# A change to a kernel

A Trainium2 kernel in raw Bass. Each change is traced through the code before it is run; then its result is given, and at the end why.

## The inputs

From the reference program:

~~~python
D_MODEL = 1024
BATCH = 1
SEQ = 256
DEPTH = 1
DEC_BATCH = 1
DEC_SEQ = 1024
PAST_LEN = 128
D_MIX = D_MODEL
POOL_WIDTH = D_MIX // 2
POOL_WINDOWS = (2, 4, 8, 16)
POOL_GROUP = POOL_WIDTH // len(POOL_WINDOWS)
MLSTM_WIDTH = D_MIX - POOL_WIDTH
MLSTM_HEADS = 4
MLSTM_HEAD_DIM = MLSTM_WIDTH // MLSTM_HEADS
CHUNK = 128
N_GATE_COLS = 4 * MLSTM_HEADS
OFF_POOL = 0
OFF_Q = OFF_POOL + POOL_WIDTH
OFF_K = OFF_Q + MLSTM_WIDTH
OFF_V = OFF_K + MLSTM_WIDTH
OFF_O = OFF_V + MLSTM_WIDTH
OFF_G = OFF_O + MLSTM_WIDTH
P_IN = OFF_G + N_GATE_COLS
N_GROUPS = 4
EXPERTS_PER_GROUP = 8
N_EXPERTS = N_GROUPS * EXPERTS_PER_GROUP
TOP_K_INNER = 2
D_EXPERT = D_MODEL // 2
MOE_BLOCK = 128
EPS = 1e-6
kernel_name = "hymba_pool_mlstm_hmoe_encoder"
_drawn_inputs = setup_inputs
def setup_inputs(seed: int = 0) -> dict:
    key = jax.random.key(seed)
    ks = jax.random.split(key, 20)
    f32 = jnp.float32
    nrm = lambda k, shape, s: jax.random.normal(k, shape, f32) * s
    H = MLSTM_HEADS
    i_bias = nrm(ks[6], (DEPTH, 2 * H), 0.1)
    f_bias = jnp.tile(jnp.linspace(3.0, 6.0, H, dtype=f32), 2)[None, :] + nrm(ks[7], (DEPTH, 2 * H), 0.1)
    return {
        "x_prompt": nrm(ks[0], (BATCH, SEQ, D_MODEL), 1.0),
        "x_sample": nrm(ks[1], (DEC_BATCH, DEC_SEQ, D_MODEL), 1.0),
        "norm1_g": 1.0 + nrm(ks[2], (DEPTH, D_MODEL), 0.05),
        "w_in": nrm(ks[3], (DEPTH, D_MODEL, P_IN), D_MODEL ** -0.5),
        "pool_w": nrm(ks[4], (DEPTH, len(POOL_WINDOWS), POOL_GROUP, POOL_GROUP), POOL_GROUP ** -0.5),
        "pool_scale": 1.0 + nrm(ks[5], (DEPTH, POOL_WIDTH), 0.1),
        "gate_b": jnp.concatenate([i_bias, f_bias], axis=-1),
        "head_norm_g": 1.0 + nrm(ks[8], (DEPTH, MLSTM_WIDTH), 0.05),
        "w_out": nrm(ks[9], (DEPTH, D_MIX, D_MODEL), D_MIX ** -0.5),
        "norm2_g": 1.0 + nrm(ks[10], (DEPTH, D_MODEL), 0.05),
        "router_group_w": nrm(ks[11], (DEPTH, D_MODEL, N_GROUPS), D_MODEL ** -0.5),
        "router_group_b": nrm(ks[12], (DEPTH, N_GROUPS), 0.01),
        "router_expert_w": nrm(ks[13], (DEPTH, D_MODEL, N_GROUPS, EXPERTS_PER_GROUP), D_MODEL ** -0.5),
        "router_expert_b": nrm(ks[14], (DEPTH, N_GROUPS, EXPERTS_PER_GROUP), 0.01),
        "expert_w_gate": nrm(ks[15], (DEPTH, N_EXPERTS, D_MODEL, D_EXPERT), D_MODEL ** -0.5),
        "expert_w_up": nrm(ks[16], (DEPTH, N_EXPERTS, D_MODEL, D_EXPERT), D_MODEL ** -0.5),
        "expert_w_down": nrm(ks[17], (DEPTH, N_EXPERTS, D_EXPERT, D_MODEL), D_EXPERT ** -0.5),
        "final_norm_g": 1.0 + nrm(ks[18], (D_MODEL,), 0.05),
    }
def setup_inputs(seed=0):
    import zlib
    import numpy as np
    out = dict(_drawn_inputs(seed))
    spreads = {}
    factors = {'router_group_b': 3.399, 'router_expert_b': 3.554}
    for name, (base, spread) in spreads.items():
        noise = np.random.default_rng([zlib.crc32(name.encode()), seed]).standard_normal(out[name].shape)
        drawn = base * np.exp(spread * noise) if base else spread * noise
        out[name] = __import__('jax').numpy.asarray(drawn.astype(out[name].dtype))
    for name, factor in factors.items():
        out[name] = (out[name] * factor).astype(out[name].dtype)
    return out
~~~

## The kernel

This version passes the check below. Parts that the changes do not touch are left out, as marked.

~~~python
from contextlib import ExitStack
import numpy as np
import concourse.bass as bass
from concourse import mybir
F32 = mybir.dt.float32
F32R = mybir.dt.float32r
BF16 = mybir.dt.bfloat16
I32 = mybir.dt.int32
ALU = mybir.AluOpType
ACT = mybir.ActivationFunctionType
AX = mybir.AxisListType
P = 128
KB = 1024
EPS = 1e-6
MASKED = -1e30
def build(nc, x_prompt, x_sample, norm1_g, w_in, pool_w, pool_scale, gate_b, head_norm_g, w_out,
# ... lines 17 to 20 left out
    T = S0 + S1
    NT = T // P
    C0 = S0 // P
    KD = D // P
    NG = pool_w.shape[1]
    WINDOWS = (2, 4, 8, 16)
    H = head_norm_g.shape[1] // P
# ... lines 28 to 30 left out
    E = GR * EPG
    F = expert_w_gate.shape[3]
    KF = F // P
    NL = GR + E
# ... lines 35 to 37 left out
    xn2_dram = nc.dram_tensor("xn2_scratch", (T, D), F32).ap()
    y_dram = nc.dram_tensor("expert_rows", (2 * T + P, D), F32).ap()
    list_dram = nc.dram_tensor("row_lists", (E * CAP, 1), I32).ap()
    pooled_dram = nc.dram_tensor("pooledT", (PW, T), F32).ap()
    ogate_dram = nc.dram_tensor("ogateT", (MW, T), F32).ap()
    def tokens(t, a, b):
        return (a[0, t * P:(t + 1) * P, :] if t < C0 else b[0, (t - C0) * P:(t - C0 + 1) * P, :])
    base = (nc.sbuf_base + 63) // 64 * 64
    top = [base]
    def at(name, off, shape, dt):
        return nc.alloc_sbuf_tensor_at(name, shape, dt, offset=off)
    def const(name, shape, dt=F32):
        size = int(np.prod(shape[1:])) * (2 if dt == BF16 else 4)
        off = top[0]
        top[0] += (size + 31) // 32 * 32
        return at(name, off, shape, dt)
    ident = const("ident", [P, P])
    identb = const("identb", [P, P], BF16)
    maskb = const("maskb", [P, 2, P], BF16)
# ... lines 57 to 63 stand in the diff
    hgain = const("hgain", [P, H])
    gbias = const("gbias", [64, 2])
    rw = const("rw", [P, KD, NL])
    rbias = const("rbias", [P, NL])
    ramp_i = const("ramp_i", [P, EPG + E], I32)
    ramp = const("ramp", [P, EPG])
    ebase = const("ebase", [P, E])
# ... lines 71 to 82 stand in the diff
    mlast = const("mlast", [64, NT])
    rgs = const("rgs", [P, NT, GR])
    rd21 = const("rd21", [P, NT])
    wts = const("wts", [P, 4, NT])
    chosen = const("chosen", [P, NT, E], BF16)
    half_steps = const("half_steps", [1, 4], I32)
    R0 = (top[0] + 63) // 64 * 64
    X0 = R0
    xT_hi = at("xT_hi", X0, [P, KD, T], F32R)
    xT_lo = at("xT_lo", X0 + 40 * KB, [P, KD, T], F32R)
    W0 = X0 + 80 * KB
    w_hi = at("w_hi", W0, [P, 4, KD, P], F32R)
    w_lo = at("w_lo", W0 + 16 * KB, [P, 4, KD, P], F32R)
    w_st = at("w_st", W0 + 32 * KB, [P, 2, KD, P], F32)
    Q0 = W0 + 40 * KB
    qT = at("qT", Q0, [P, H, T], F32)
    kT = at("kT", Q0 + 20 * KB, [P, H, T], F32)
    v = at("v", Q0 + 40 * KB, [P, NT, H, P + 1], F32)
# ... lines 101 to 107 left out
    xn = at("xn", A0 + 12 * KB, [P, 2, D], F32)
    g1_b = at("g1_b", A0 + 20 * KB, [P, D], F32)
    junk = at("junk", A0 + 24 * KB, [P, D], F32)
    g_i, g_f, g_e, g_b, g_m = (at(n, A0 + 5 * KB * i, [64, T], F32)
                               for i, n in enumerate(("g_i", "g_f", "g_e", "g_b", "g_m")))
    V0 = Q0 + 40 * KB + 4 * NT * H * (P + 1)
    ev = at("ev", V0, [P, 4, 512], F32)
    END = V0 + 8 * KB
    assert END <= nc.sbuf_usable_end, (END, nc.sbuf_usable_end, R0)
    h_fb = at("h_fb", X0, [P, 2, NT, MW], F32)
    wo_hi = at("wo_hi", X0 + 40 * KB, [P, KD, D], F32R)
    state = at("state", X0 + 72 * KB, [P, 2, H, P + 1], F32)
    dn = at("dn", X0 + 77 * KB, [P, 2, 2], F32)
    rdn = at("rdn", X0 + 77 * KB + 64, [P, 2, 2], F32)
    wo_lo = at("wo_lo", W0, [P, KD, D], F32R)
# ... lines 123 to 129 stand in the diff
        c_off[0] += (int(np.prod(shape[1:])) * 4 + 31) // 32 * 32
        return at(name, off, shape, dt)
    mixf = cbuf("mixf", [P, 2, KD, P])
    mix_hi = cbuf("mix_hi", [P, 2, KD, P], F32R)
    mix_lo = cbuf("mix_lo", [P, 2, KD, P], F32R)
    xn2T = cbuf("xn2T", [P, KD, P])
    x1 = at("x1", END - 4 * NT * D, [P, NT, D], F32)
    g2_b = at("g2_b", X0 + 72 * KB, [P, D], F32)
    og = at("og", X0 + 76 * KB, [P, 2, H, P], F32)
    xn2 = at("xn2", W0 + 32 * KB, [P, 2, D], F32)
    sq_c = at("sq_c", X0 + 36 * KB, [P, D], F32)
    assert c_off[0] <= END - 4 * NT * D
    m_off = [X0]
# ... lines 143 to 163 left out
    gf_b = at("gf_b", X0, [P, D], F32)
    f_y = at("f_y", X0 + 4 * KB, [P, NT, 2, D], F32)
    f_sq = at("f_sq", X0 + (4 + 8 * NT) * KB, [P, D], F32)
    psum = nc.alloc_psum_tensor("psum", [P, 8, 512], F32)
# ... lines 168 to 170 left out
    with ctx:
        ctx.enter_context(nc.allow_non_contiguous_dma(reason="one word to a partition"))
        def sem(name):
            return ctx.enter_context(nc.semaphore(name))
        consts_in, g1_in, list_set = sem("consts_in"), sem("g1_in"), sem("list_set")
        x_load = [sem(f"x_load{i}") for i in range(3)]
        w_load = [sem(f"w_load{i}") for i in range(2)]
        ev_out = [sem(f"ev_out{i}") for i in range(4)]
        pool_step, consts_done, bias_zero, edges_done, gate_slot_zero = (
            sem(n) for n in ("pool_step", "consts_done", "bias_zero", "edges_done", "gate_slot_zero"))
        sq_done, root_done, xn_done, xt_ready, xhi_done, xlo_done = (
            sem(n) for n in ("sq_done", "root_done", "xn_done", "xt_ready", "xhi_done", "xlo_done"))
# ... lines 183 to 193 stand in the diff
        g2_in = sem("g2_in")
        xc_in = [sem(f"xc_in{i}") for i in range(2)]
        hsum_done, hss_done, hroot_done, hrecip_done, hn_done, hT_ready, mixf_done, mixhi_done, mixlo_done = (
            sem(n) for n in ("hsum_done", "hss_done", "hroot_done", "hrecip_done", "hn_done", "hT_ready", "mixf_done",
                             "mixhi_done", "mixlo_done"))
        out_ready, x1_done, x1root_done, xn2_done, xn2T_ready, xn2T_done, logits_ready, logits_taken = (
            sem(n) for n in ("out_ready", "x1_done", "x1root_done", "xn2_done", "xn2T_ready", "xn2T_done", "logits_ready",
                             "logits_taken"))
        xn2_out = [sem(f"xn2_out{i}") for i in range(2)]
        list_out = [sem(f"list_out{i}") for i in range(2)]
        chosen_done, rank_ready, slots_done, count_ready, rounds_done, wexp_done, wts_done = (
            sem(n) for n in ("chosen_done", "rank_ready", "slots_done", "count_ready", "rounds_done", "wexp_done",
                             "wts_done"))
        e_load = [sem(f"e_load{i}") for i in range(NST)]
        row_load = [sem(f"row_load{i}") for i in range(2)]
        gx_load = [sem(f"gx_load{i}") for i in range(2)]
        ehi_done, elo_done, piece_used, row_done, rows_copied, ext_ready, exhi_done, exlo_done = (
            sem(n) for n in ("ehi_done", "elo_done", "piece_used", "row_done", "rows_copied",
                             "ext_ready", "exhi_done", "exlo_done"))
        sg_done, h_ready, ht_ready, hthi_done, htlo_done, y_left, y_right, y_out, row_step = (
            sem(n) for n in ("sg_done", "h_ready", "ht_ready", "hthi_done", "htlo_done", "y_left", "y_right", "y_out",
                             "row_step"))
        f_in = [sem(f"f_in{i}") for i in range(NT)]
        f_out, gf_in, f_sum, f_root, f_done = sem("f_out"), sem("gf_in"), sem("f_sum"), sem("f_root"), sem("f_done")
        pool_past = sem("pool_past")
        dve_step, act_step = sem("dve_step"), sem("act_step")
        block = ctx.enter_context(nc.Block())
        U, G, O, K, Q, VV = 0, NG, NG + 1, NG + 1 + H, NG + 1 + 2 * H, NG + 1 + 3 * H
        NSL = VV + H
# ... lines 223 to 229 stand in the diff
                proj += [(kind, first + c, s) for c in range(count)]
                if kind == "o" and s < 2:
                    mixer_after[len(proj) - 1] = (2 * s, 2 * s + 1)
        NPROJ = len(proj)
        last_use = {m: n + 1 for n, (_, m, _) in enumerate(proj)}
        def act_results(n):
            return sum(kind in "ukq" for kind, _, _ in proj[:n])
# ... lines 237 to 249 left out
        for n, (kind, m, s) in enumerate(proj):
# ... lines 251 to 259 left out
        NU = 4 * NT
        def unit(n):
            step, pair, d = n // 4, n // 2 % 2, n % 2
# ... lines 263 to 269 left out
        def wait(eng, s, value):
            if not isinstance(value, int) or value >= 1:
                eng.wait_ge(s, value)
# ... lines 273 to 286 left out
        def _(sp):
            def slice_in(m):
                if m >= 2:
                    sp.wait_ge(wlo_done, m - 1)
                if m == G:
                    sp.wait_ge(gate_slot_zero, 1)
                    for blk in range(4):
                        c = GATES + H * blk
                        sp.dma_start(w_st[:, m % 2, :, 32 * blk:32 * blk + H],
                                     w_in[0, :, c:c + H].rearrange("(p k) n -> p k n", k=KD)).then_inc(w_load[m % 2], 16)
# ... lines 297 to 311 left out
            ):
                sp.dma_start(dst, src).then_inc(consts_in, 16)
            sp.wait_ge(bias_zero, 1)
            for d in range(2):
                for kind in range(2):
                    c = kind * 2 * H + d * H
                    sp.dma_start(gbias[32 * d:32 * d + H, kind:kind + 1],
                                 gate_b[0:1, c:c + H].rearrange("a h -> h a")).then_inc(consts_in, 16)
# ... lines 320 to 330 left out
            sp.wait_ge(h_done, NU)
            sp.wait_ge(state_done, NU)
            sp.dma_start(g2_b[:, :], norm2_g[0:1, :].broadcast_to([P, D])).then_inc(g2_in, 16)
# ... lines 334 to 341 left out
            def piece_in(piece, src, d2):
                number, slot, _, _ = piece
                wait(sp, elo_done, number - NST + 1)
                dst = e_st[:, slot, :, :]
                sp.dma_start(dst if d2 else dst.rearrange("p a n -> p (a n)"), src).then_inc(e_load[slot], 16)
# ... lines 347 to 371 left out
            last = 2 * n_half - 1
# ... lines 373 to 375 left out
            sp.dma_start(gf_b[:, :], final_norm_g.rearrange("(a d) -> a d", a=1).broadcast_to([P, D])).then_inc(gf_in, 16)
            for t in range(NT):
                for k in range(2):
                    sp.dma_start(f_y[:, t, k, :], y_dram[k * T + t * P:k * T + (t + 1) * P, :]).then_inc(f_in[t], 16)
# ... lines 380 to 384 left out
        def _(pool):
# ... lines 386 to 389 left out
            for t in range(3):
                x_in_tile(t)
                if t == 0:
                    pool.dma_start(g1_b[:, :], norm1_g[0:1, :].broadcast_to([P, D])).then_inc(g1_in, 16)
            pool.memset(gbias[:, :], 0.0).then_inc(bias_zero, 1)
            pool.memset(ident[:, :], 0.0).then_inc(pool_step, 1)
            pool.memset(epsc[:, :], EPS).then_inc(consts_done, 1)
            pool.memset(onec[:, :], 1.0).then_inc(consts_done, 1)
            pool.wait_ge(pool_step, 1)
            pool.affine_select(out=ident[:, :], in_=ident[:, :], compare_op=ALU.not_equal, fill=1.0, base=0,
                               pattern=[[-1, P]], channel_multiplier=1).then_inc(consts_done, 1)
            for t in range(3, NT):
                x_in_tile(t)
            pool.memset(zero_row[:, :], 0.0).then_inc(consts_done, 1)
            pool.memset(onesb[:, :], 1.0).then_inc(consts_done, 1)
            for tile, value in ((identb[:, :], 0.0), (maskb[:, :, :], 0.0), (laterb[:, :], 1.0), (sel[:, :, :], 0.0),
                                (edge[:, :, :], 1.0)):
                pool.memset(tile, value).then_inc(pool_step, 1)
            pool.wait_ge(pool_step, 6)
            pool.affine_select(out=identb[:, :], in_=identb[:, :], compare_op=ALU.not_equal, fill=1.0, base=0,
                               pattern=[[-1, P]], channel_multiplier=1).then_inc(consts_done, 1)
            for d, sign in enumerate((1, -1)):
                pool.affine_select(out=maskb[:, d, :], in_=maskb[:, d, :], compare_op=ALU.is_ge, fill=MASKED, base=0,
# ... lines 413 to 422 stand in the diff
                for j in range(w // 2 - 1):
                    pool.memset(edge[:, g, 15 - j:16 - j], w / (j + 1 + w // 2)).then_inc(edges_done, 1)
            pool.iota(rowval[:, :, :], pattern=[[T, 2], [P, NT]], base=0, channel_multiplier=1).then_inc(consts_done, 1)
            pool.iota(sentinel[:, :], pattern=[[0, E * CAP // 80 // P], [1, P]], base=2 * T,
                      channel_multiplier=0).then_inc(pool_step, 1)
            pool.iota(ramp_i[:, 0:EPG], pattern=[[-1, EPG]], base=EPG, channel_multiplier=0).then_inc(pool_step, 1)
            pool.iota(ramp_i[:, EPG:EPG + E], pattern=[[CAP, E]], base=0, channel_multiplier=0).then_inc(pool_step, 1)
            pool.wait_ge(pool_step, 9)
            pool.tensor_copy(ramp[:, :], ramp_i[:, 0:EPG]).then_inc(consts_done, 1)
            pool.tensor_copy(ebase[:, :], ramp_i[:, EPG:EPG + E]).then_inc(consts_done, 1)
            pool.dma_start(list_dram.rearrange("(q n) a -> q (n a)", q=80), sentinel[:, :]).then_inc(list_set, 16)
            for i, (kind, c, s) in enumerate(ring):
                a, n = SEGS[s]
                dram = ogate_dram if kind == "o" else pooled_dram
                pool.wait_ge(ev_full, i + 1)
                pool.dma_start(dram[c * P:(c + 1) * P, a:a + n], ev[:, i % 4, 0:n]).then_inc(ev_out[i % 4], 16)
            pool.wait_ge(list_set, 16)
            for t in order:
                pool.wait_ge(h_done, complete_after(t))
                pool.tensor_tensor(h_fb[:, 0, t, :], h_fb[:, 0, t, :], h_fb[:, 1, t, :], ALU.add).then_inc(hsum_done, 1)
# ... lines 443 to 448 left out
            for i, t in enumerate(order):
# ... lines 450 to 458 left out
            def list_in(i, b):
                wait(pool, rows_copied, i - 1)
                wait(pool, ext_ready, i - 1)
# ... lines 462 to 493 left out
            rows_out(2 * n_half - 1, 1)
        @block.tensor
        def _(pe):
            def product3(out, a, b, start, stop):
                (a_hi, a_lo), (b_hi, b_lo) = a, b
                pe.matmul(out, a_hi, b_hi, start=start, stop=False)
                pe.matmul(out, a_hi, b_lo, start=False, stop=False)
                return pe.matmul(out, a_lo, b_hi, start=False, stop=stop)
            def x_transposes(t):
                pe.wait_ge(xn_done, t + 1)
                if t >= 2:
                    pe.wait_ge(xlo_done, t - 1)
                for k in range(KD):
                    last = pe.transpose(psum[:, 4 + 2 * (t % 2) + k // 4, (k % 4) * P:(k % 4 + 1) * P],
                                        xn[:, t % 2, k:D:KD], ident[:, :])
                last.then_inc(xt_ready, 1)
            pe.wait_ge(consts_done, 3)
            for t in range(4):
                x_transposes(t)
            def mix_pooled(g):
                pe.wait_ge(pooled, g + 1)
                for s in range(len(SEGS)):
# ... lines 516 to 521 left out
                    for col, seq, m in parts:
                        first = pos[seq] + a + col - (S0 if seq else 0)
                        last = pe.matmul(out[:, col:col + m], wpool[:, g, :], u_ext[:, g, first:first + m],
                                         start=True, stop=True)
                    last.then_inc(mixer_ready, 1)
            pe.wait_ge(consts_in, 16 * 11)
            for n, (kind, m, s) in enumerate(proj):
# ... lines 529 to 532 left out
                for k in range(KD):
                    last = product3(psum[:, n % 4, 0:length], (w_hi[:, m % 4, k, :], w_lo[:, m % 4, k, :]),
                                    (xT_hi[:, k, a:a + length], xT_lo[:, k, a:a + length]), k == 0, k == KD - 1)
                last.then_inc(proj_ready, 1)
                if n < NT - 4:
                    x_transposes(4 + n)
                for g in mixer_after.get(n, ()):
                    mix_pooled(g)
                if kind == "o" and n + 1 < NPROJ and proj[n + 1][0] == "k":
# ... lines 542 to 554 stand in the diff
                n = NPROJ + t
                if t == 0:
                    pe.wait_ge(wlo_done, NSL)
                bank_free(pe, n)
                for k in range(KD):
                    tok = slice(t * P, (t + 1) * P)
                    last = product3(psum[:, n % 4, :], (xT_hi[:, k, tok], xT_lo[:, k, tok]),
                                    (w_hi[:, :, k, :], w_lo[:, :, k, :]), k == 0, k == KD - 1)
                last.then_inc(proj_ready, 1)
            def unit_scores(n):
                step, pair, d, ck = unit(n)
# ... lines 566 to 573 stand in the diff
                    last = pe.matmul(psum[:, 4 * d, (2 + hh_) * P:(3 + hh_) * P], kT[:, h, tok], qT[:, h, tok],
                                     start=True, stop=True)
                last.then_inc(kq_ready, 1)
# ... lines 577 to 603 stand in the diff
            pe.wait_ge(v_ones, 1)
            pe.wait_ge(state_zero, 1)
            pe.wait_ge(cols_done, 1)
            unit_scores(0)
            for n in range(NU):
                if n + 1 < NU:
                    unit_scores(n + 1)
                unit_rows(n)
            def h_transposes(i):
# ... lines 613 to 615 left out
                for k in range(H):
                    last = pe.transpose(psum[:, 4, k * P:(k + 1) * P], h_fb[:, 0, order[i], k * P:(k + 1) * P],
                                        ident[:, :])
                last.then_inc(hT_ready, 1)
            def out_rows(t, half):
                if half == 0:
# ... lines 622 to 624 left out
                for k in range(KD):
                    c = slice(half * 512, (half + 1) * 512)
                    last = product3(psum[:, 2 * (t % 2) + half, :], (mix_hi[:, t % 2, k, :], mix_lo[:, t % 2, k, :]),
                                    (wo_hi[:, k, c], wo_lo[:, k, c]), k == 0, k == KD - 1)
                if half == 1:
                    last.then_inc(out_ready, 1)
            def xn2_transposes(t):
# ... lines 632 to 634 left out
                for k in range(KD):
                    last = pe.transpose(psum[:, 5 + k // 4, (k % 4) * P:(k % 4 + 1) * P], xn2[:, t % 2, k:D:KD],
                                        ident[:, :])
                last.then_inc(xn2T_ready, 1)
            def router(t, ranks_read):
# ... lines 640 to 644 left out
                for k in range(KD):
                    last = pe.matmul(psum[:, 7, 0:NL], xn2T[:, k, :], rw[:, k, :], start=(k == 0), stop=(k == KD - 1))
                last.then_inc(logits_ready, 1)
            def ranks(t):
                pe.wait_ge(chosen_done, t + 1)
                for t2 in range(t):
                    pe.matmul(psum[:, 7, 64:64 + E], onesb[:, :], chosen[:, t2, :], start=(t2 == 0), stop=False)
# ... lines 652 to 658 stand in the diff
            for t in range(NT + 3):
                if 0 <= t - 3 < NT and t != NT + 1:
                    ranks(t - 3)
                if t < NT:
                    out_rows(t, 0)
# ... lines 664 to 675 left out
            for t in range(NT):
                last = pe.matmul(psum[:, 7, 128:128 + E], onesb[:, :], chosen[:, t, :], start=(t == 0), stop=(t == NT - 1))
            last.then_inc(count_ready, 1)
            def ex_transposes(i, b):
                pe.wait_ge(gx_load[b], slot_loads(i, b))
                wait(pe, exlo_done, i)
                for k in range(KD):
                    last = pe.transpose(psum[:, 2 + k // 4, (k % 4) * P:(k % 4 + 1) * P], gx[:, b, k:D:KD], ident[:, :])
                last.then_inc(ext_ready, 1)
            def gate_up(i, b):
                pe.wait_ge(exlo_done, i + 1)
                wait(pe, h_ready, i)
                for c in range(8):
                    number, _, r, _ = gu_piece(i, c)
                    pe.wait_ge(elo_done, number + 1)
                    for kk in range(2):
                        k = 2 * (c // 2) + kk
                        last = product3(psum[:, c % 2, :], (ex_hi[:, b, k, :], ex_lo[:, b, k, :]),
                                        (e_hi[:, r, kk, :], e_lo[:, r, kk, :]), k == 0, k == KD - 1)
                    last.then_inc(piece_used, 1)
            def down(piece, i):
                pe.wait_ge(htlo_done, i + 1)
                wait(pe, y_left, i)
                wait(pe, y_right, i)
                for c in range(4):
                    number, _, r, _ = piece(c)
                    pe.wait_ge(elo_done, number + 1)
                    for half in range(2):
                        last = product3(psum[:, 4 + half, :], (ht_hi[:, c, :], ht_lo[:, c, :]),
                                        (e_hi[:, r, half, :], e_lo[:, r, half, :]), c == 0, c == 3)
                    last.then_inc(piece_used, 1)
            def h_turn(i):
                pe.wait_ge(h_ready, i + 1)
                for k in range(KF):
                    last = pe.transpose(psum[:, 6, k * P:(k + 1) * P], hh[:, k:F:KF], ident[:, :])
                last.then_inc(ht_ready, 1)
# ... lines 712 to 728 left out
        def _(act):
            steps = [0]
            def link(ins):
                steps[0] += 1
                ins.then_inc(act_step, 1)
                act.wait_ge(act_step, steps[0])
            def w_part(m):
# ... lines 736 to 738 left out
                act.activation(w_hi[:, m % 4, :, :], w_st[:, m % 2, :, :], ACT.Copy).then_inc(whi_done, 1)
# ... lines 740 to 749 left out
            def take(n):
                kind, m, s = proj[n]
                a, length = SEGS[s]
                src = psum[:, n % 4, 0:length]
                if kind != "g":
                    act.wait_ge(proj_ready, n + 1)
                if kind == "u":
                    act.wait_ge(pads_zero, 1)
                    parts = [(0, pos[0], S0), (S0, pos[1], length - S0)] if s == 0 else [(0, pos[1] + a - S0, length)]
                    for col, first, w in parts:
                        ins = act.activation(u_ext[:, m, first:first + w], src[:, col:col + w], ACT.Copy)
                    ins.then_inc(act_took, 1)
                elif kind == "o":
                    i = place["o", m - O, s]
                    ring_slot(i)
                    act.activation(ev[:, i % 4, 0:length], src, ACT.Sigmoid).then_inc(ev_full, 1)
# ... lines 766 to 771 stand in the diff
                if s == len(SEGS) - 1 and m + 4 < NSL:
                    w_part(m + 4)
                if kind == "o" and m == O + 1 and s == 0:
                    act.wait_ge(g_abs, 1)
                    act.activation(g_e[:, :], g_e[:, :], ACT.Exp).then_inc(g_exp, 1)
                    act.wait_ge(g_exp, 1)
                    act.activation(g_e[:, :], g_e[:, :], ACT.Ln, bias=onec[0:64, :], scale=1.0).then_inc(g_ln, 1)
                for g in mixer_after.get(n, ()):
                    for s2 in range(len(SEGS)):
# ... lines 781 to 783 left out
                        act.activation(ev[:, i % 4, 0:SEGS[s2][1]], psum[:, 4 + (3 * g + s2) % 4, 0:SEGS[s2][1]],
                                       ACT.Copy, scale=pscale[:, g:g + 1]).then_inc(ev_full, 1)
            act.wait_ge(consts_done, 2)
            for t in range(NT):
# ... lines 788 to 791 left out
                act.activation(stat[:, 1, t:t + 1], stat[:, 0, t:t + 1], ACT.Sqrt, bias=epsc[:, :],
                               scale=1.0 / D).then_inc(root_done, 1)
# ... lines 794 to 799 left out
            take(1)
            x_part(NT - 1)
            for n in range(2, NPROJ):
                take(n)
            act.wait_ge(turned, 1)
# ... lines 805 to 816 stand in the diff
                act.wait_ge(proj_ready, NPROJ + t + 1)
                src = psum[:, (NPROJ + t) % 4, :].rearrange("p (h n) -> p h n", h=H)
                if t == 0:
                    act.wait_ge(v_ones, 1)
                act.activation(v[:, t, 0:H - 1, 0:P], src[:, 1:H, :], ACT.Copy)
                act.activation(v[:, t, H - 1, 0:P], src[:, 0, :], ACT.Copy).then_inc(v_took, 1)
            for i in range(4):
                act.wait_ge(ev_out[i], 16 * len(ring[i::4]))
            act.wait_ge(cols_done, 1)
            def head_squares(i):
                t = order[i]
                act.wait_ge(hsum_done, i + 1)
                for h in range(H):
# ... lines 830 to 833 left out
            for n in range(NU):
                step, pair, d, ck = unit(n)
                while squared < NT and complete_after(order[squared]) + 5 <= n:
                    head_squares(squared)
                    squared += 1
                act.wait_ge(kq_ready, n + 1)
                if n >= 2:
                    act.wait_ge(kv_ready, n - 1)
# ... lines 842 to 848 stand in the diff
                    act.wait_ge(s_done, n - 1)
                for hh_ in range(2):
                    r = d * H + 2 * pair + hh_
                    ins = act.activation(wgt[:, d, hh_, :], psum[:, 4 * d + 1, hh_ * P:(hh_ + 1) * P], ACT.Exp,
                                         bias=cols[:, ck, 0, r:r + 1])
                ins.then_inc(wgt_done, 1)
                if n % 4 == 3 and step < KD:
                    i = step
                    act.wait_ge(wo_load[i % 2], 16 * (i // 2 + 1))
                    act.activation(wo_hi[:, i, :], w_st[:, i % 2, :, :].rearrange("p k n -> p (k n)"),
                                   ACT.Copy).then_inc(wohi_done, 1)
            def head_roots(first, stop):
                act.wait_ge(hss_done, stop)
                act.activation(hstat[:, 1, first:stop, :], hstat[:, 0, first:stop, :], ACT.Sqrt, bias=epsc[:, :],
                               scale=1.0 / P).then_inc(hroot_done, 1)
            def norm_heads(i):
# ... lines 865 to 867 left out
                for h in range(H):
                    ins = act.activation(h_fb[:, 0, t, h * P:(h + 1) * P], h_fb[:, 0, t, h * P:(h + 1) * P], ACT.Copy,
                                         scale=hstat[:, 1, i, h:h + 1])
                ins.then_inc(hn_done, 1)
            def mix_hi_part(i):
# ... lines 873 to 875 left out
                act.activation(mix_hi[:, i % 2, :, :], mixf[:, i % 2, :, :], ACT.Copy).then_inc(mixhi_done, 1)
            def second_root(i):
# ... lines 878 to 881 left out
                act.activation(stat[:, 3, i:i + 1], stat[:, 2, i:i + 1], ACT.Sqrt, bias=epsc[:, :],
                               scale=1.0 / D).then_inc(x1root_done, 1)
# ... lines 884 to 898 left out
            act.wait_ge(h_done, NU)
# ... lines 900 to 912 left out
            act.activation(rd21[:, :], rd21[:, :], ACT.Exp).then_inc(wexp_done, 1)
            def hi_part(piece):
                number, slot, r, loads = piece
                act.wait_ge(e_load[slot], 16 * loads)
                wait(act, piece_used, number - NRG + 1)
                act.activation(e_hi[:, r, :, :], e_st[:, slot, :, :], ACT.Copy).then_inc(ehi_done, 1)
# ... lines 919 to 924 left out
            def ht_hi_part(i):
                act.wait_ge(ht_ready, i + 1)
                act.activation(ht_hi[:, :, :], psum[:, 6, :].rearrange("p (k n) -> p k n", k=KF),
                               ACT.Copy).then_inc(hthi_done, 1)
            def y_half(i, b, whole):
                act.wait_ge(piece_used, whole)
                act.activation(yo[:, b, 0:512], psum[:, 4, :], ACT.Copy).then_inc(y_left, 1)
            def silu(i):
                act.wait_ge(piece_used, gu_piece(i, 7)[0] + 1)
                wait(act, h_ready, i)
# ... lines 935 to 969 left out
            for t in range(NT):
# ... lines 971 to 974 left out
                act.activation(wts[:, 3, t:t + 1], wts[:, 2, t:t + 1], ACT.Sqrt, bias=epsc[:, :],
                               scale=1.0 / D).then_inc(f_root, 1)
        @block.vector
        def _(dve):
            steps = [0]
            def link(ins):
                steps[0] += 1
                ins.then_inc(dve_step, 1)
                dve.wait_ge(dve_step, steps[0])
# ... lines 984 to 1015 left out
            def pool_group(g):
# ... lines 1017 to 1019 left out
                src, bufs, r = u_ext[:, g, :], (ps_a, ps_b), 1
# ... lines 1021 to 1055 left out
            def gates_in(s, n):
# ... lines 1057 to 1061 left out
                dve.tensor_scalar(g_f[:, a:a + length], psum[64:P, n % 4, 0:length], gbias[:, 1:2], None,
                                  ALU.add).then_inc(gates_took, 1)
            def gate_rows():
                dve.wait_ge(g_ln, 1)
# ... lines 1066 to 1089 left out
                link(dve.scalar_tensor_tensor(out=g_b[:, :], in0=g_f[:, :], scalar=-1.0, in1=g_m[:, :],
                                              op0=ALU.mult, op1=ALU.subtract))
                link(dve.tensor_tensor(chunked(g_f), chunked(g_e), per_chunk(mlast), ALU.subtract))
                link(turn(g_m, g_e))
                link(turn(g_e, g_i))
                link(turn(g_i, g_b))
                turn(g_b, g_f)
                dve.tensor_tensor(mlast[:, :], mprev[:, :], mlast[:, :], ALU.subtract).then_inc(rows_ready, 1)
            for n, (kind, m, s) in enumerate(proj):
                if kind == "g":
# ... lines 1100 to 1102 left out
                if kind == "g" and s == len(SEGS) - 1:
                    dve.wait_ge(gates_took, 3)
                    dve.scalar_tensor_tensor(out=g_e[:, :], in0=g_f[:, :], scalar=-1.0, in1=g_f[:, :],
                                             op0=ALU.mult, op1=ALU.min).then_inc(g_abs, 1)
                    dve.wait_ge(edges_done, N_EDGE)
                    pool_group(0)
                    pool_group(1)
# ... lines 1110 to 1116 stand in the diff
            def pair_of(x):
# ... lines 1118 to 1152 stand in the diff
                if n < NU:
                    weighted(n)
                if n >= 1:
                    heads_out(n - 1)
                if n % 4 == 0 and 1 <= n // 4 <= KD:
# ... lines 1158 to 1161 left out
            def mix(i):
# ... lines 1163 to 1165 left out
                for k in range(H):
                    ins = dve.scalar_tensor_tensor(out=mixf[:, b, NG + k, :], in0=psum[:, 4, k * P:(k + 1) * P],
                                                   scalar=hgain[:, k:k + 1], in1=og[:, b, k, :],
                                                   op0=ALU.mult, op1=ALU.mult)
# ... lines 1170 to 1175 left out
            def residual(i):
# ... lines 1177 to 1180 left out
                dve.tensor_tensor(x1_t, x1_t, two(2 * b), ALU.add).then_inc(x1_done, 1)
            def second_norm(i):
# ... lines 1183 to 1190 left out
                dve.scalar_tensor_tensor(out=xn2[:, b, :], in0=x1[:, t, :], scalar=stat[:, 3, i:i + 1],
                                         in1=g2_b[:, :], op0=ALU.mult, op1=ALU.mult).then_inc(xn2_done, 1)
# ... lines 1193 to 1204 left out
            def route(t):
                dve.wait_ge(logits_ready, t + 1)
                wait(dve, chosen_done, t)
                dve.tensor_tensor(rt[:, 16:16 + NL], psum[:, 7, 0:NL], rbias[:, :], ALU.add).then_inc(logits_taken, 1)
# ... lines 1209 to 1226 left out
                dve.tensor_tensor(chosen[:, t, :], both[:, 0:E], both[:, E:2 * E], ALU.add).then_inc(chosen_done, 1)
            def list_rows(t):
                dve.wait_ge(rank_ready, t + 1)
                wait(dve, slots_done, t)
# ... lines 1231 to 1235 left out
            def head_reciprocal(part, first, stop):
                dve.wait_ge(hroot_done, part)
                dve.reciprocal(hstat[:, 1, first:stop, :], hstat[:, 1, first:stop, :]).then_inc(hrecip_done, 1)
            dve.wait_ge(consts_done, N_CONST)
            dve.wait_ge(h_done, NU)
# ... lines 1241 to 1382 left out
~~~

## The check

Each version is built for the chip and then run in the instruction-level simulator with its race detector on. The run must end, and the outputs must be finite and agree with the reference within bounds. A version can fail by a data race, a semaphore race, a deadlock, NaN or inf, wrong values, a read of memory that it has not written, or a refusal by the build. The simulator fills memory that was never written with NaN and refuses most reads of bytes that still belong to an earlier tile. The race detector takes semaphore waits and drains, with what follows from them, as order. Queue order serves between TensorE's matmuls and transposes, except in the row-tile case below; on another engine it does not order a compute instruction's write after an earlier compute instruction's read, whatever the distance. It also counts as data races, when nothing orders them, two engines on one PSUM bank and 32-partition quadrant, reads included; two matmuls from different row tiles of one tiling mode into one bank and quadrant; and two Pool instructions in which different Q7 cores both read or both write the same 16 partitions, the cores being counted from each operand's start partition. A wait on an engine's compute instruction covers its earlier compute instructions. Most reads of SBUF or PSUM bytes last written under another tensor's name are refused, padding included.

## Change 1, to the kernel above

~~~diff
--- before.py
+++ after.py
@@ -57,7 +57,7 @@
     laterb = const("laterb", [P, P], BF16)
     onesb = const("onesb", [P, P], BF16)
     zero_row = const("zero_row", [64, P])
-    sel = const("sel", [64, 8, P])
+    sel = const("sel", [P, 8, P])
     edge = const("edge", [P, NG, 16])
     wpool = const("wpool", [P, NG, P])
     pscale = const("pscale", [P, NG])
@@ -71,12 +71,13 @@
     rowval = const("rowval", [P, 2, NT], I32)
     epsc = const("epsc", [P, 1])
     onec = const("onec", [P, 1])
-    cols = const("cols", [P, NT, 4, 8])
+    cols = const("cols", [P, NT, 3, 8])
     decay = const("decay", [P, 8, NT])
     stat = const("stat", [P, 4, NT])
     hstat = const("hstat", [P, 2, NT, H])
     slot_i = const("slot_i", [P, NT, 2], I32)
-    negm = const("negm", [64, T])
+    tok_rows = const("tok_rows", [P, T])
+    negm, e_inter = tok_rows[0:64], tok_rows[64:P]
     rt = at("rt", top[0] - 4 * T, [P, 512], F32)
     sentinel = at("sentinel", top[0] - 4 * T, [80, E * CAP // 80], I32)
     mprev = const("mprev", [64, NT])
@@ -123,7 +124,7 @@
     uk = at("uk", V0, [P, 2, 2, P], F32)
     wgt = at("wgt", V0 + 2 * KB, [P, 2, 2, P], F32)
     sT = at("sT", V0 + 4 * KB, [P, 2, 2, P], F32)
-    tq = at("tq", X0 + 77 * KB + 128, [P, 2, 2, P + 1], F32)
+    qi = at("qi", X0 + 77 * KB + 128, [P, 2, 2, P], F32)
     c_off = [Q0]
     def cbuf(name, shape, dt=F32):
         off = c_off[0]
@@ -183,11 +184,11 @@
         pads_zero, whi_done, wlo_done, proj_ready, act_took, gates_took, v_took = (
             sem(n) for n in ("pads_zero", "whi_done", "wlo_done", "proj_ready", "act_took", "gates_took", "v_took"))
         pooled, mixer_ready, ev_full = sem("pooled"), sem("mixer_ready"), sem("ev_full")
-        g_abs, g_exp, g_ln, rows_ready, turned, dec_ready, cols_done, v_ones, state_zero = (
+        g_abs, g_exp, g_ln, rows_ready, turned, dec_ready, cols_done, v_ones, state_zero, e_inter_done = (
             sem(n) for n in ("g_abs", "g_exp", "g_ln", "rows_ready", "turned", "dec_ready", "cols_done", "v_ones",
-                             "state_zero"))
-        kq_ready, nm_ready, uk_done, wgt_done, s_done, kv_ready, num_done, state_done, h_done = (
-            sem(n) for n in ("kq_ready", "nm_ready", "uk_done", "wgt_done", "s_done", "kv_ready", "num_done", "state_done", "h_done"))
+                             "state_zero", "e_inter_done"))
+        kq_ready, nm_ready, uk_done, wgt_done, s_done, qi_done, kv_ready, rdn_done, state_done, h_done = (
+            sem(n) for n in ("kq_ready", "nm_ready", "uk_done", "wgt_done", "s_done", "qi_done", "kv_ready", "rdn_done", "state_done", "h_done"))
         wo_load = [sem(f"wo_load{i}") for i in range(2)]
         wohi_done, wolo_done = sem("wohi_done"), sem("wolo_done")
         c_in = [sem(f"c_in{i}") for i in range(2)]
@@ -223,7 +224,7 @@
         COL = {U: 0, Q: PW, K: PW + MW, VV: PW + 2 * MW, O: PW + 3 * MW}
         GATES = PW + 4 * MW
         N_EDGE = sum(w - 1 for w in WINDOWS)
-        N_CONST = 20
+        N_CONST = 28
         proj, mixer_after = [], {}
         for first, count, kind in ((U, NG, "u"), (G, 1, "g"), (O, H, "o"), (K, H, "k"), (Q, H, "q")):
             for s in range(len(SEGS)):
@@ -413,10 +414,13 @@
                                    pattern=[[sign, P]], channel_multiplier=-sign).then_inc(consts_done, 1)
             pool.affine_select(out=laterb[:, :], in_=laterb[:, :], compare_op=ALU.is_ge, fill=0.0, base=-1,
                                pattern=[[1, P]], channel_multiplier=-1).then_inc(consts_done, 1)
-            for r in range(2 * H):
-                pool.affine_select(out=sel[:, r, :], in_=sel[:, r, :], compare_op=ALU.not_equal, fill=1.0,
-                                   base=-(32 * (r // H) + r % H), pattern=[[0, P]],
-                                   channel_multiplier=1).then_inc(consts_done, 1)
+            for half in range(2):
+                if half:
+                    pool.wait_ge(consts_done, 9 + 2 * H)
+                for r in range(2 * H):
+                    pool.affine_select(out=sel[:, r, :], in_=sel[:, r, :], compare_op=ALU.not_equal, fill=1.0,
+                                       base=-(64 * half + 32 * (r // H) + r % H), pattern=[[0, P]],
+                                       channel_multiplier=1).then_inc(consts_done, 1)
             for g, w in enumerate(WINDOWS):
                 for j in range(w // 2):
                     pool.memset(edge[:, g, j:j + 1], w / (j + w // 2)).then_inc(edges_done, 1)
@@ -542,13 +546,13 @@
                     pe.wait_ge(ev_full, place["a", NG - 1, 2] + 1)
                     pe.wait_ge(rows_ready, 1)
                     for c in range(NT):
-                        for kind4, row in enumerate((g_m, g_e, g_i, g_b)):
-                            o = (c % 3) * 144 + kind4 * 36
+                        for kind, row in enumerate((g_m, g_i, g_b)):
+                            o = (c % 3) * 108 + kind * 36
                             last = pe.transpose(psum[:, 4 + c // 3, o:o + 36], row[0:36, c * P:(c + 1) * P],
                                                 ident[0:36, 0:36])
                     last.then_inc(turned, 1)
                     for r in range(2 * H):
-                        last = pe.matmul(psum[:, 7, 256 + r * NT:256 + (r + 1) * NT], sel[:, r, :], mlast[:, :],
+                        last = pe.matmul(psum[:, 7, 256 + r * NT:256 + (r + 1) * NT], sel[0:64, r, :], mlast[:, :],
                                          start=True, stop=True)
                     last.then_inc(dec_ready, 1)
             for t in range(NT):
@@ -566,8 +570,7 @@
                 tok = slice(ck * P, (ck + 1) * P)
                 heads = (2 * pair, 2 * pair + 1)
                 if n >= 2:
-                    pe.wait_ge(state_done, n - 1)
-                    pe.wait_ge(wgt_done, n - 1)
+                    pe.wait_ge(qi_done, n - 1)
                 for hh_, h in enumerate(heads):
                     pe.transpose(psum[:, 4 * d, hh_ * P:(hh_ + 1) * P], kT[:, h, tok], ident[:, :])
                 for hh_, h in enumerate(heads):
@@ -577,27 +580,25 @@
                 for hh_, h in enumerate(heads):
                     out = psum[:, 4 * d + 1, hh_ * P:(hh_ + 1) * P]
                     pe.matmul(out, identb[:, :], maskb[:, d, :], start=True, stop=False)
-                    last = pe.matmul(out, sel[:, d * H + h, :], negm[:, tok], start=False, stop=True)
+                    pe.matmul(out, sel[0:64, d * H + h, :], negm[:, tok], start=False, stop=True)
+                for hh_, h in enumerate(heads):
+                    last = pe.matmul(psum[:, 4 * d + 1, (2 + hh_) * P:(3 + hh_) * P], sel[64:P, d * H + h, :],
+                                     e_inter[:, tok], start=True, stop=True)
                 last.then_inc(nm_ready, 1)
             def unit_rows(n):
                 step, pair, d, ck = unit(n)
-                tok = slice(ck * P, (ck + 1) * P)
                 heads = (2 * pair, 2 * pair + 1)
+                pe.wait_ge(qi_done, n + 1)
                 if n >= 2:
-                    pe.wait_ge(num_done, n - 1)
-                if n >= 4:
-                    pe.wait_ge(state_done, n - 3)
+                    pe.wait_ge(h_done, n - 1)
+                    pe.wait_ge(state_done, n - 1)
                 for hh_, h in enumerate(heads):
-                    pe.matmul(psum[:, 4 * d + 3, hh_ * (P + 1):(hh_ + 1) * (P + 1)], qT[:, h, tok],
-                              state[:, d, h, :], start=True, stop=True)
-                pe.wait_ge(s_done, n + 1)
-                pe.wait_ge(uk_done, n + 1)
-                for hh_, h in enumerate(heads):
-                    last = pe.matmul(psum[:, 4 * d + 2, hh_ * (P + 1):(hh_ + 1) * (P + 1)], sT[:, d, hh_, :],
-                                     v[:, ck, h, :], start=True, stop=True)
+                    out = psum[:, 4 * d + 2, hh_ * (P + 1):(hh_ + 1) * (P + 1)]
+                    pe.matmul(out, qi[:, d, hh_, :], state[:, d, h, :], start=True, stop=False)
+                    last = pe.matmul(out, sT[:, d, hh_, :], v[:, ck, h, :], start=False, stop=True)
                 if carries(step):
                     for hh_, h in enumerate(heads):
-                        last = pe.matmul(psum[:, 4 * d, hh_ * (P + 1):(hh_ + 1) * (P + 1)], uk[:, d, hh_, :],
+                        last = pe.matmul(psum[:, 4 * d + 3, hh_ * (P + 1):(hh_ + 1) * (P + 1)], uk[:, d, hh_, :],
                                          v[:, ck, h, :], start=True, stop=True)
                 last.then_inc(kv_ready, 1)
             pe.wait_ge(v_took, NT)
@@ -652,7 +653,7 @@
                 pe.matmul(psum[:, 7, 64:64 + E], laterb[:, :], chosen[:, t, :], start=(t == 0),
                           stop=True).then_inc(rank_ready, 1)
             pe.wait_ge(wolo_done, KD)
-            pe.wait_ge(num_done, NU)
+            pe.wait_ge(h_done, NU)
             pe.wait_ge(consts_done, N_CONST)
             h_transposes(0)
             h_transposes(1)
@@ -766,6 +767,8 @@
                 elif kind == "k":
                     if m == K and s == 0:
                         act.wait_ge(dec_ready, 1)
+                        act.activation(e_inter, g_e[:, :], ACT.Exp).then_inc(e_inter_done, 1)
+                        act.wait_ge(e_inter_done, 1)
                     act.activation(kT[:, m - K, a:a + length], src, ACT.Copy, scale=float(P) ** -0.5).then_inc(act_took, 1)
                 elif kind == "q":
                     act.activation(qT[:, m - Q, a:a + length], src, ACT.Copy).then_inc(act_took, 1)
@@ -805,12 +808,12 @@
             act.wait_ge(dec_ready, 1)
             for b in range(4):
                 cs = min(3, NT - 3 * b)
-                for kind4 in range(4):
+                for kind in range(3):
                     for d in range(2):
-                        src = psum[:, 4 + b, 0:cs * 144].rearrange("p (c r) -> p c r", c=cs)
-                        o = kind4 * 36 + 32 * d
-                        act.activation(cols[:, 3 * b:3 * b + cs, kind4, d * H:(d + 1) * H], src[:, :, o:o + H],
-                                       ACT.Exp if kind4 else ACT.Copy)
+                        src = psum[:, 4 + b, 0:cs * 108].rearrange("p (c r) -> p c r", c=cs)
+                        o = kind * 36 + 32 * d
+                        act.activation(cols[:, 3 * b:3 * b + cs, kind, d * H:(d + 1) * H], src[:, :, o:o + H],
+                                       ACT.Exp if kind else ACT.Copy)
             act.activation(decay[:, :, :], psum[:, 7, 256:256 + 2 * H * NT].rearrange("p (r c) -> p r c", r=2 * H),
                            ACT.Exp).then_inc(cols_done, 1)
             for t in range(NT):
@@ -842,7 +845,7 @@
                 for hh_ in range(2):
                     r = d * H + 2 * pair + hh_
                     ins = act.activation(uk[:, d, hh_, :], psum[:, 4 * d, hh_ * P:(hh_ + 1) * P], ACT.Copy,
-                                         scale=cols[:, ck, 3, r:r + 1])
+                                         scale=cols[:, ck, 2, r:r + 1])
                 ins.then_inc(uk_done, 1)
                 act.wait_ge(nm_ready, n + 1)
                 if n >= 2:
@@ -1110,7 +1113,7 @@
                     gate_rows()
                     pool_group(2)
                     pool_group(3)
-            dve.wait_ge(dec_ready, 1)
+            dve.wait_ge(e_inter_done, 1)
             dve.memset(v[:, :, :, P:P + 1], 1.0).then_inc(v_ones, 1)
             dve.wait_ge(proj_ready, NPROJ + NT)
             dve.memset(state[:, :, :, :], 0.0).then_inc(state_zero, 1)
@@ -1118,35 +1121,37 @@
                 return x[:, 0:2 * (P + 1)].rearrange("p (h n) -> p h n", h=2)
             def weighted(n):
                 step, pair, d, ck = unit(n)
+                tok = slice(ck * P, (ck + 1) * P)
                 dve.wait_ge(wgt_done, n + 1)
                 if n >= 2:
                     dve.wait_ge(kv_ready, n - 1)
                 dve.tensor_tensor(sT[:, d, :, :], psum[:, 4 * d, 2 * P:4 * P].rearrange("p (h n) -> p h n", h=2),
                                   wgt[:, d, :, :], ALU.mult).then_inc(s_done, 1)
+                dve.tensor_tensor(qi[:, d, :, :], qT[:, 2 * pair:2 * pair + 2, tok],
+                                  psum[:, 4 * d + 1, 2 * P:4 * P].rearrange("p (h n) -> p h n", h=2),
+                                  ALU.mult).then_inc(qi_done, 1)
             def heads_out(n):
                 step, pair, d, ck = unit(n)
                 r = d * H + 2 * pair
                 dve.wait_ge(kv_ready, n + 1)
+                num = pair_of(psum[:, 4 * d + 2, :])
+                wait(dve, h_done, n - 1)
+                link(dve.tensor_tensor(dn[:, d, :], num[:, :, P], cols[:, ck, 1, r:r + 2], ALU.max))
+                link(dve.scalar_tensor_tensor(out=dn[:, d, :], in0=num[:, :, P], scalar=-1.0,
+                                              in1=dn[:, d, :], op0=ALU.mult, op1=ALU.max))
+                dve.reciprocal(rdn[:, d, :], dn[:, d, :]).then_inc(rdn_done, 1)
                 if carries(step):
                     for hh_ in range(2):
                         ins = dve.scalar_tensor_tensor(
                             out=state[:, d, 2 * pair + hh_, :], in0=state[:, d, 2 * pair + hh_, :],
                             scalar=decay[:, r + hh_, step:step + 1],
-                            in1=psum[:, 4 * d, hh_ * (P + 1):(hh_ + 1) * (P + 1)], op0=ALU.mult, op1=ALU.add)
+                            in1=psum[:, 4 * d + 3, hh_ * (P + 1):(hh_ + 1) * (P + 1)], op0=ALU.mult, op1=ALU.add)
                 else:
                     ins = dve.memset(state[:, d, 2 * pair:2 * pair + 2, :], 0.0)
                 ins.then_inc(state_done, 1)
-                wait(dve, h_done, n - 1)
-                link(dve.tensor_tensor(tq[:, d, :, :], pair_of(psum[:, 4 * d + 3, :]),
-                                       cols[:, ck, 1, r:r + 2].unsqueeze(2).broadcast_to([P, 2, P + 1]), ALU.mult))
-                dve.tensor_tensor(tq[:, d, :, :], tq[:, d, :, :], pair_of(psum[:, 4 * d + 2, :]), ALU.add).then_inc(num_done, 1)
-                dve.wait_ge(num_done, n + 1)
-                link(dve.tensor_tensor(dn[:, d, :], tq[:, d, :, P], cols[:, ck, 2, r:r + 2], ALU.max))
-                link(dve.scalar_tensor_tensor(out=dn[:, d, :], in0=tq[:, d, :, P], scalar=-1.0,
-                                              in1=dn[:, d, :], op0=ALU.mult, op1=ALU.max))
-                link(dve.reciprocal(rdn[:, d, :], dn[:, d, :]))
+                dve.wait_ge(rdn_done, n + 1)
                 dve.tensor_tensor(h_fb[:, d, ck, 2 * pair * P:(2 * pair + 2) * P].rearrange("p (h n) -> p h n", h=2),
-                                  tq[:, d, :, 0:P], rdn[:, d, :].unsqueeze(2).broadcast_to([P, 2, P]),
+                                  num[:, :, 0:P], rdn[:, d, :].unsqueeze(2).broadcast_to([P, 2, P]),
                                   ALU.mult).then_inc(h_done, 1)
             dve.wait_ge(cols_done, 1)
             for n in range(NU + 1):
~~~

### Trace

1. Hunks, in order.
- `sel` grows to [P, 8, P], with the same bytes per partition.
- `cols` goes from 4 kinds to 3. `negm` becomes `tok_rows[0:64]`, and the new `e_inter` is `tok_rows[64:P]`. `rt` and `sentinel` still alias these bytes at `top[0] - 4 * T`.
- `qi` [P,2,2,P] replaces `tq` at the same offset.
- Semaphores `e_inter_done`, `qi_done` and `rdn_done` are added; `num_done` goes.
- `N_CONST` goes from 20 to 28.
- Pool: the `sel` selects run in two halves, with `wait_ge(consts_done, 9 + 2 * H)` between them.
- PE: three gate transposes at stride 108; the decay matmul uses `sel[0:64]`.
- `unit_scores`: waits on `qi_done`; new matmuls `sel[64:P]` x `e_inter` write bank 4d+1, columns 256..511.
- `unit_rows`: `qi`x`state` and `sT`x`v` accumulate in bank 4d+2; `uk`x`v` moves to bank 4d+3; waits change.
- PE waits on `h_done` instead of `num_done`.
- ACT: `e_inter = Exp(g_e)`; `cols` unpacking at 108; the `uk` scale uses kind 2.
- DVE: the `v` memset waits on `e_inter_done`; new `qi` product; `heads_out` is rewritten.

2. Is the `consts_done` count right? Before the selects, Pool increments for `epsc`, `onec`, `ident`, `zero_row`, `onesb`, `identb`, two `maskb` and `laterb`, which gives 9. Half 0 adds 8, giving 17 = 9 + 2·4, so the wait orders half 1 after half 0's writes to `sel`. Half 1 brings 25; `rowval`, `ramp` and `ebase` bring 28 = `N_CONST`. The old 20 was 9 + 8 + 3. For r = 5 (d=1, h=1), half 0 fills partition 33 and half 1 fills partition 97. Within `sel[64:P]`, 97 is row 33, matching the gate row layout 32d + h.

3. Who writes `e_inter` before its first read? ACT writes it at the first "k" take, after `dec_ready`. PE raises `dec_ready` after `pe.wait_ge(rows_ready, 1)`, so `link(turn(g_m, g_e))` and `link(turn(g_e, g_i))` are complete. It is the same `g_e` that the old code transposed as kind 1.
- ACT then waits on `e_inter_done` before writing `kT`. `qT` at Q0 and `kT` come later on ACT, so they cannot overwrite `g_e` early.
- The DVE memset of `v` now also waits on `e_inter_done`, which covers `g_e` if it lies under `v`. The offset `A0` is left out.
- PE reads `e_inter` after `pe.wait_ge(v_ones, 1)`, which follows `e_inter_done`.
- `sentinel` covers partitions 0..79, and the `list_dram` DMA reads it. Partitions 64..79 are now overwritten by `e_inter`. `negm` is written in `gate_rows` behind a wait that is left out, and the `e_inter` write follows `rows_ready`. That link depends on unseen lines.

4. Is the `cols` layout consistent? With NT = 1280/128 = 10, chunk c goes to bank 4 + c//3 at (c%3)·108 + kind·36. The largest end in banks 4 to 6 is 216 + 72 + 36 = 324. Chunk 9 uses bank 7, columns 0..107, clear of the decay block at 256..335. The kinds are now g_m, g_i, g_b. Old index 2 becomes 1 (the `dn` floor) and old index 3 becomes 2 (the `uk` scale). Both reads were renumbered that way.

5. Bank 4d+1 in `unit_scores`, with n = 0 (d=0, pair=0, bank 1). PE issues in this order:
- `matmul(bank1[0:128], identb, maskb)`, contraction over 128 partitions.
- `matmul(bank1[0:128], sel[0:64, 0, :], negm)`, operands on partitions 0..63.
- The same two for head 1 into columns 128..255.
- `matmul(bank1[256:384], sel[64:P, 0, :], e_inter)` and `bank1[384:512]`, operands on partitions 64..127.

The Trainium skill, "TensorE: Matmul & The Clock Gate", says the row tile position comes from the operands' start partition in SBUF. So the `negm` matmul is a 64-row tile at row 0 and the `e_inter` matmul is a 64-row tile at row 64. Both have 128 output columns, so both write all four quadrants of bank 1.

6. Does anything order these two? The last `sel[0:64]` matmul of head 1 is followed directly by the first `sel[64:P]` matmul. No `wait_ge` and no `then_inc` stands between them; the increment on `nm_ready` is on the last matmul only. The Trainium skill, "PSUM — Partial Sum Buffer", says different row tiles may not use one bank at the same time, that software must synchronise them, and that disjoint columns of a bank and quadrant still collide. The check states that PE queue order does not serve across row tiles, and counts two such matmuls of one tiling mode in one bank and quadrant as a race. Both are 64x128 tiles. The pair arises at n = 0 in bank 1 and at n = 1 in bank 5, on every schedule.

7. Do the written-bits survive? The `e_inter` matmuls have `start=True` and clear bank 1's bits after both mask groups have finished. Only bits are cleared, so columns 0..255 keep their data. In bank 4d+2, head 0 uses columns 0..128 and finishes before head 1 opens 129..257. The sums are sound.

8. Reuse of banks 4d and 4d+1 at unit n, after `qi_done >= n-1`. At n = 2 this means `qi` of unit 0 is done. That covers `sT`(0), earlier on DVE, and `wgt_done >= 1`, which covers ACT's `uk` and `wgt` reads of banks 0 and 1. The dropped `state_done` wait guarded bank 4d for the state update, which now reads 4d+3. DVE reads bank 4d+1 only after `wgt_done >= n+1`, and that follows `nm_ready`.

9. `unit_rows(n)` waits on `qi_done >= n+1`, which covers `sT`, `uk` and `qi`. `h_done` and `state_done >= n-1` free banks 4d+2 and 4d+3 from unit n-2. They also cover the update of the same `state` slice by unit n-4. `weighted` waits on `kv_ready >= n-1` before rewriting `qi` and `sT`. The state update follows `kv_ready >= n+1`.

10. Is there a cycle? PE order is scores(0), scores(1), rows(0), scores(2). DVE order is weighted(0), weighted(1), heads_out(0), weighted(2).
- scores(2) needs `qi`(0), which is available.
- rows(2) needs `qi`(2) and `h_done >= 1`; weighted(2) needs `kv_ready >= 1` from rows(0).
- At n = 39, rows needs `qi_done` 40 and `h_done` 38, both produced earlier.

Every wait can be met.

11. `heads_out`. Each instruction takes at most one PSUM tensor input. `dn` and `rdn` slot d are guarded by `h_done >= n-1`. The two `link` calls and `rdn_done` order the chain. `qi` takes 2048 bytes against `tq`'s 2064. Scaling `qT` per token column by `e_inter` equals the old per-row scale of the `q`·`state` product.

12. Weighing. Counts, layouts, waits and arithmetic hold. The `sentinel` overlap rests on unseen lines and is only possible. The row-0 and row-64 matmuls into bank 4d+1 without a semaphore are certain from unit 0. The version should fail by a data race, as a PSUM bank conflict across row tiles.

Verdict before the run: it fails with a data race (chance of passing: 7 in 100).

### Result

The version failed with a data race.

~~~text
PsumBankConflict: PSUM bank conflict (core 0): PE WRITE(psum) and the earlier PE WRITE(psum) both use PSUM bank 1, partitions 0-31, and nothing orders them: the earlier instruction is PE instruction #1606 and engine PE is only synchronized with PE instructions through #1598. PSUM collision: two Tensor Engine matmuls from different row tiles (stationary operands at SBUF partitions 0 and 64, tiling mode 64x128) write the same PSUM bank quadrant (partitions 0-127 and 0-127) without ordering. The PE array runs different row tiles of one tiling mode concurrently; on trn2 this is NRT error 1004 (PSUM_COLLISION) at 4 or more fp32 columns per matmul and silently wrong sums at 1-2 columns.
Prior Instruction I-2790 :  PE Matmult out=[dt.float32@psum_set+640:[[4096, 128], [1, 128]]] in=[dt.float32@tok_rows_74_set:[[1280, 64], [1, 128]], dt.float32@sel_55_set+128:[[1024, 64], [1, 128]]] start_tensor_calc=False stop_tensor_calc=True tile_size=(64, 128) tile_position=(0, 0) 
Current Instruction I-2791 :  PE Matmult out=[dt.float32@psum_set+768:[[4096, 128], [1, 128]]] in=[dt.float32@tok_rows_74_set+81920:[[1280, 64], [1, 128]], dt.float32@sel_55_set+65536:[[1024, 64], [1, 128]]] start_tensor_calc=True stop_tensor_calc=True tile_size=(64, 128) tile_position=(64, 0) 
~~~

## Trying a fix

Step 6 found this fault. Prior I-2790 is the `negm` matmul at tile_position (0, 0), and current I-2791 the `e_inter` matmul at (64, 0). Both write bank 1, and PE is synchronized only through #1598, short of #1606. A completion wait between the two groups must order them.

~~~diff
--- before.py
+++ after.py
@@ -185,4 +185,5 @@
             sem(n) for n in ("pads_zero", "whi_done", "wlo_done", "proj_ready", "act_took", "gates_took", "v_took"))
         pooled, mixer_ready, ev_full = sem("pooled"), sem("mixer_ready"), sem("ev_full")
+        negm_added = sem("negm_added")
         g_abs, g_exp, g_ln, rows_ready, turned, dec_ready, cols_done, v_ones, state_zero, e_inter_done = (
             sem(n) for n in ("g_abs", "g_exp", "g_ln", "rows_ready", "turned", "dec_ready", "cols_done", "v_ones",
@@ -581,5 +582,7 @@
                     out = psum[:, 4 * d + 1, hh_ * P:(hh_ + 1) * P]
                     pe.matmul(out, identb[:, :], maskb[:, d, :], start=True, stop=False)
-                    pe.matmul(out, sel[0:64, d * H + h, :], negm[:, tok], start=False, stop=True)
+                    last = pe.matmul(out, sel[0:64, d * H + h, :], negm[:, tok], start=False, stop=True)
+                last.then_inc(negm_added, 1)
+                pe.wait_ge(negm_added, n + 1)
                 for hh_, h in enumerate(heads):
                     last = pe.matmul(psum[:, 4 * d + 1, (2 + hh_) * P:(3 + hh_) * P], sel[64:P, d * H + h, :],
~~~

The second head's `negm` matmul raises `negm_added` once per unit, and the wait for n + 1 covers both heads before either `e_inter` matmul. PE waits only on work already issued, so no cycle arises. On reuse of the bank, `qi_done` orders unit n after unit n-2. One semaphore is added. The remaining risks are the `sentinel` overlap, which rests on left-out lines, and a wrong value or race that the early stop hid. Chance of passing: 85 in 100.

The patched version passed the check.

The run confirms that one completion wait per unit closes the row-tile conflict in banks 1 and 5, and no second fault appeared; the patched version was not run on a chip. This cures the fault and keeps the whole change. It gives up any overlap between the `negm` and `e_inter` matmuls of a unit. "A completion wait between the two groups must order them": separate banks or one shared row tile would also do.

## Why change 1 failed

The deciding rule is that two row tiles of one tiling mode may not write one bank and quadrant unordered, and that TensorE queue order does not count between them. The check states it, and the Trainium skill, "PSUM — Partial Sum Buffer", agrees. Before the change, no tile at row 64 shared the bank of the `negm` matmul. A chip would be harmed: each matmul writes 128 fp32 columns, past the threshold for error 1004 (not run on a chip).

The trace in hindsight. Steps 5 and 6 decided the forecast, and they hold: they derive two row tiles from the operands' start partitions and find no semaphore between them.

Step 3 rested on left-out lines twice: the offset `A0` of `g_e`, and the wait that orders the `list_dram` read of `sentinel` before the `e_inter` write. The failing run stopped at unit 0 with no report on either. The patched version keeps both as they were and passed, so neither was a fault under the check. It also keeps the counts, layouts, waits and arithmetic of steps 2, 4 and 7 to 11, apart from the added semaphore and wait. The bank 5 conflict at n = 1 was not reached in the failing run; the new wait covers it too.

To carry over. When a change adds a matmul whose operands start at a new SBUF partition such as 64, list the other matmuls of the same tile size that write its PSUM bank and quadrants. Different row tiles there need to be ordered, for example by a semaphore wait on completion, or need separate banks, even on disjoint columns.
